# A change to a kernel

A Trainium2 kernel in raw Bass. Each change is traced through the code before it is run; then its result is given, and at the end why.

## The inputs

From the reference program:

~~~python
D_MODEL = 1024
BATCH = 1
SEQ = 256
DEPTH = 1
MOBA_HEADS = 8
HEAD_DIM = 64
MOBA_WIDTH = MOBA_HEADS * HEAD_DIM
MOBA_BLOCK = 256
MOBA_TOPK = 3
MOBA_Q_CHUNK = 32
ROPE_THETA = 500000.0
ROPE_DIM = HEAD_DIM // 4
RWKV_HEADS = 8
RWKV_WIDTH = RWKV_HEADS * HEAD_DIM
RWKV_DECAY_LORA = 64
RWKV_AAA_LORA = 64
RWKV_GATE_LORA = 128
RWKV_SHIFT_WIDTH = 3 * RWKV_WIDTH + RWKV_DECAY_LORA + RWKV_AAA_LORA + RWKV_GATE_LORA
GN_EPS = 64e-5
IN_SIZES = (MOBA_WIDTH, MOBA_WIDTH, MOBA_WIDTH, RWKV_SHIFT_WIDTH, 2 * D_MODEL)
IN_WIDTH = sum(IN_SIZES)
PEER_HEADS = 8
PEER_NKEYS = 128
PEER_EXPERTS = PEER_NKEYS * PEER_NKEYS
PEER_QDIM = 256
PEER_HALF = PEER_QDIM // 2
PEER_TOPK = 16
PEER_CHUNK = 128
RMS_EPS = 1e-6
NEG_INF = -1e30
NSA_HEADS = 8
NSA_KV_HEADS = 2
NSA_GROUP = NSA_HEADS // NSA_KV_HEADS
NSA_HEAD_DIM = 128
CMP_BLOCK = 32
CMP_STRIDE = 16
CMP_HIDDEN = 256
SEL_BLOCK = 64
SEL_TOPK = 16
WINDOW = 512
NSA_Q_BLOCK = 64
MLA_HEADS = 8
MLA_Q_RANK = 384
MLA_KV_RANK = 256
def setup_inputs(seed=0):
    out = dict(first_inputs(seed))
    for name, value in second_inputs(seed + 1).items():
        if name != "x":
            out[name + "_2"] = value
    return out
def setup_inputs(seed=0):
    import zlib
    import numpy as np
    out = dict(_drawn_inputs(seed))
    spreads = {}
    factors = {'b_ada': 3.548,
     'norm1_g': 5.045,
     'q_norm_g': 8.0,
     'k_norm_g': 8.0,
     'rwkv_w2': 6.459,
     'rwkv_k_k': 32.446,
     'rwkv_k_a': 4.026,
     'rwkv_ln_g': 22.42,
     'rwkv_ln_b': 58.282,
     'norm2_g': 3.846,
     'b_ada_2': 3.708,
     'attn_norm_2': 8.0,
     'ffn_norm_2': 14.9,
     'nsa_q_norm_2': 8.0,
     'nsa_kc_norm_2': 91.175,
     'nsa_ks_norm_2': 8.0,
     'nsa_kw_norm_2': 8.0,
     'cmp_k_pe_2': 5.174,
     'mla_cq_norm_2': 8.0,
     'mla_ckv_norm_2': 8.0,
     'mla_q_norm_2': 8.0,
     'mla_k_norm_2': 8.0,
     'b_conv_2': 33.562,
     'cmp_v_pe_2': 6.534}
    for name, (base, spread) in spreads.items():
        noise = np.random.default_rng([zlib.crc32(name.encode()), seed]).standard_normal(out[name].shape)
        drawn = base * np.exp(spread * noise) if base else spread * noise
        out[name] = __import__('jax').numpy.asarray(drawn.astype(out[name].dtype))
    for name, factor in factors.items():
        out[name] = (out[name] * factor).astype(out[name].dtype)
    return out
~~~

## The kernel

This version passes the check below. Parts that the changes do not touch are left out, as marked.

~~~python
from contextlib import ExitStack
import numpy as np
import concourse.bass as bass
from concourse import mybir
F32 = mybir.dt.float32
F32R = mybir.dt.float32r
BF16 = mybir.dt.bfloat16
I32 = mybir.dt.int32
U32 = mybir.dt.uint32
ALU = mybir.AluOpType
ACT = mybir.ActivationFunctionType
AX = mybir.AxisListType.X
# ... lines 13 to 18 left out
MH, MD = 8, 64
RN = 64
CH = 64
NCH = S // CH
PAIRS = 4
UN = PAIRS * NCH
# ... lines 25 to 34 left out
PHASES = [("w_in", 26), ("gates1", 16), ("proj", 8), ("w_out", 8), ("wq", 16), ("peer", 2 * NK),
# ... lines 36 to 43 left out
COUNT = dict(PHASES)
WIDTH = {"uq": 768, "uk": 512, "uv": 512}
COUNT.update(uk=4, uq=6, uv=4)
BESIDE = [("cmp_k", t) for t in range(8)] + [("cmp_v", t) for t in range(8)]
MIX = [tile for pair in zip([(name, t) for name in ("uk", "uq", "uv") for t in range(COUNT[name])], BESIDE)
       for tile in pair] + BESIDE[14:]
MIX_AT = {tile: FIRST["mix"] + i for i, tile in enumerate(MIX)}
RINGED = ["w_in", "gates1", "proj", "w_out", "wq", "w_in2", "uk", "uq", "uv", "late", "w_o"]
RING0 = {}
_n = 0
for _name in RINGED:
    RING0[_name] = _n
    _n += COUNT[_name]
SLOTS = 6
BANKS = 3
HSLOTS = 3
SPLIT = ["w_in", "gates1", "wq", "peer", "w_in2", "w_o", "ffn"]
# ... lines 61 to 64 left out
SKIP = {"w_in": 4, "gates1": GATE_SPLIT, "peer": EARLY}
# ... lines 66 to 81 left out
    COL[_name] = _n
    _n += _count
NCOL = _n
# ... lines 85 to 91 stand in the diff
          ("mla_cos", 256), ("mla_sin", 256), ("causal", 384), ("cmp_mask", TT * NCMP), ("cmp_valid", TT), ("fold", 30)]
def offsets(parts):
    at, n = {}, 0
# ... lines 95 to 98 left out
C1_AT, NC1 = offsets(CONST1)
S1_AT, NS1 = offsets(SELECT1)
C2_AT, NC2 = offsets(CONST2)
def shape_constants():
    p, f = np.arange(128)[:, None], np.arange(128)[None, :]
# ... lines 104 to 110 stand in the diff
    def rotation(width, half):
        r = np.zeros((128, 128))
        for base in range(0, 128, width):
            for i in range(half):
                r[base + half + i, base + i] = -1.0
                r[base + i, base + half + i] = 1.0
        return r
    row, lane = p % 32, np.arange(32)[None, :]
    sum_all = np.concatenate([np.tile(lane == r, (128, 1)) for r in range(4)], 1)
    sum_pair = np.concatenate([lane == 2 * r + p // 64 for r in range(2)], 1)
    sum_rope = np.concatenate([lane == p // 64, (lane < 2) & (p < 64)], 1)
# ... lines 122 to 128 stand in the diff
        inv = (np.float32(10000.0) ** (-np.arange(half, dtype=np.float32) * np.float32(2.0) / np.float32(width)))
        ang = np.arange(S, dtype=np.float32)[None, :] * inv.astype(np.float32)[:, None]
        ang = np.tile(ang, (128 // half, 1))
        return [np.cos(ang), np.where(p % width < half, 1.0, -1.0) * np.sin(ang)]
    t = np.arange(S).reshape(TT, 128).T[:, :, None]
    seen = (np.arange(NCMP) * CS + CB - 1)[None, None, :] <= t
    two = [-np.abs(rotation(64, 32)), sum_all, sum_rope, give_all,
           *table(128), *table(64), causal, np.where(seen, 0, NEG).reshape(128, -1), seen.any(-1),
           lane[:, :30] == row]
    cat = lambda parts: np.ascontiguousarray(np.concatenate([np.asarray(a, np.float32) for a in parts], 1))
    return cat(keep), cat(one), cat(two)
# ... lines 140 to 155 left out
def build_layer_pair(nc, a):
    with ExitStack() as ctx:
# ... lines 158 to 185 left out
        bank = [ctx.enter_context(nc.psum_tensor(f"bank{i}", [P, 512], F32)) for i in range(8)]
# ... lines 187 to 193 left out
        def over(ap, n):
            return ap.unsqueeze(1).to_broadcast([ap.shape[0], n, ap.shape[1]])
        r0, _ = region(arena, 0, [("zs", 3584), ("gates", 4096), ("g_rw", 1024), ("Pc", 1024), ("om", 1024),
                                  ("y", 1024), ("AR", 4096), ("G3", 4096), ("Tm", 1024), ("Xm", 1024), ("TTc", 1024),
                                  ("spare", 1024), ("BKV", 3072), ("state", 1024)])
        r0.update(region(arena, AFTER_WHI, [("const1", NC1)])[0])
        zs = r0["zs"].rearrange("p (m t) -> p m t", m=14)
        gates = r0["gates"].rearrange("p (m t) -> p m t", m=16)
        om = r0["om"].rearrange("p (m t) -> p m t", m=4)
        c1 = {n: r0["const1"][:, C1_AT[n]:C1_AT[n] + k] for n, k in CONST1}
        rA, _ = region(arena, 11776, [("qk", 2048), ("vtok", 1024), ("select1", NS1)])
        c1.update({n: rA["select1"][:, S1_AT[n]:S1_AT[n] + k] for n, k in SELECT1})
        rA.update(region(arena, 27136, [("crow", D), ("aring", ASLOTS * D), ("pos", 256)])[0])
# ... lines 207 to 219 left out
        Pc = r0["Pc"]
        g_rw = r0["g_rw"].rearrange("p (m t) -> p m t", m=4)
        yb = r0["y"]
        ARc = r0["AR"][:, 0:2048].rearrange("p (u k f) -> p u k f", u=UN, k=2)
        GL = r0["G3"].rearrange("p (u k f) -> p u k f", u=UN, k=4)
# ... lines 225 to 231 stand in the diff
        rP, _ = region(arena, 15872, [("yc", 1024), ("ysq", 1024), ("rt", 1024), ("rk", 1024), ("bon", 1024)])
        mix1 = r0["AR"][:, 0:2048].rearrange("p (m t) -> p m t", m=KT)
        mixt = r0["AR"][:, 2048:3072].rearrange("p (b k t) -> p b k t", b=2, k=2)
        rB, _ = region(arena, AFTER_WHI, [("crow", D)])
        rB.update(region(arena, 28160, [("aring", (BSLOTS - 1) * D)])[0])
        aringb = [rB["aring"][:, i * D:(i + 1) * D] for i in range(BSLOTS - 1)] + [r0["spare"]]
# ... lines 238 to 240 left out
        rG.update(region(arena, AFTER_WHI, [("ge", 768), ("crow2", D), ("iota", 128)])[0])
        rG.update(region(arena, AFTER_WHI + 768, [("away", 256), ("T3", 768)])[0])
        rG.update(region(arena, AFTER_WHI + 1920, [("ngate", 64)])[0])
        rG.update(region(arena, AFTER_WHI + 768, [("iotai", 128)])[0])
        spill = nc.dram_tensor("h_spill", [EARLY, P, S], F32, kind="Internal").ap()
        rG.update(region(xn_flat, 6 * S, [("half", AHALF)])[0])
# ... lines 247 to 297 left out
        att2.update(region(r2["XP"], 0, [("pt", 768), ("mx", 12), ("sm2", 24)])[0])
# ... lines 299 to 320 left out
        class Steps:
            def __init__(self, eng, s):
                self.eng, self.s, self.n = eng, s, 0
            def did(self, ins):
                ins.then_inc(self.s, 1)
                self.n += 1
                return self.n
            def settle(self):
                self.eng.wait_ge(self.s, self.n)
            def then(self, ins):
                self.did(ins)
                self.settle()
        def blocks(slot, k, width=128, at=0):
            return wring[:, slot, at + k * width:at + (k + 1) * width]
        def ring_tiles(pe, name, body, after=None):
            first, count, ring0 = FIRST[name], COUNT[name], RING0[name]
            def one(slot, bk, landing, ring_n):
# ... lines 338 to 340 left out
                body(slot, bank[bk]).then_inc(tile_done, 1)
            rounds = count // SLOTS if count >= 2 * SLOTS else 0
            n = 0
            if rounds and ring0 < BANKS:
                for u in range(SLOTS):
                    free = ring0 + u - BANKS + 1
                    one(slot_of(first + u), (ring0 + u) % BANKS, count_at(first + u), free if free > 0 else None)
                n, rounds = SLOTS, rounds - 1
            if rounds:
                with pe.Fori(0, rounds) as i:
                    for u in range(SLOTS):
                        t = first + n + u
                        one(slot_of(t), (ring0 + n + u) % BANKS, 16 * i + count_at(t),
                            SLOTS * i + (ring0 + n + u - BANKS + 1))
                n += rounds * SLOTS
            for k in range(n, count):
                one(slot_of(first + k), (ring0 + k) % BANKS, count_at(first + k), ring0 + k - BANKS + 1)
                if after:
                    after(k)
        def ring_tiles_split(pe, name, k0=None, k1=None):
            first, ring0 = FIRST[name], RING0[name]
            k0 = SKIP.get(name, 0) if k0 is None else k0
            k1 = COUNT[name] if k1 is None else k1
            def one(k, i=0):
# ... lines 365 to 369 left out
            if rounds:
                with pe.Fori(0, rounds) as i:
                    for k in range(k0, k0 + SLOTS):
                        one(k, i)
            for k in range(k0 + rounds * SLOTS, k1):
                one(k)
        def act_hi_of(act, name, k):
            n = FIRST[name] + k
            if k < COUNT[name]:
                act_hi(act, n, count_at(n), n - HSLOTS + 1)
        def lo_phase(eng, name, k0=None, k1=None):
            k0 = SKIP.get(name, 0) if k0 is None else k0
            k1 = COUNT[name] if k1 is None else k1
# ... lines 383 to 395 left out
        split_tiles = [FIRST[name] + k for name in SPLIT for k in range(SPLIT2 if name == "w_in2" else COUNT[name])
                       if k >= SKIP.get(name, 0) or (name == "peer" and k < EARLY_SPLIT and k != EARLY_PLAIN)]
        nth_split = {n: i + 1 for i, n in enumerate(split_tiles)}
        def act_hi(act, n, landing, used):
# ... lines 400 to 402 left out
            act.copy(whi[:, n % HSLOTS, :], wring[:, n % SLOTS, :]).then_inc(hi_ready, 1)
# ... lines 404 to 427 left out
        def matmul8_tokens(pe, bk, slot, norm=None, width=128):
            for b in range(TT):
                for k in range(KT):
                    if norm is not None and b == 0:
                        pe.wait_ge(xn_ready, KT * norm + k + 1)
                    mm = pe.matmul(bk[:, b * width:(b + 1) * width], xn[:, k, b * 128:(b + 1) * 128],
# ... lines 434 to 486 left out
        def x_upper(act, n, k):
            act.wait_ge(xn_ready, KT * n + k + 1)
            act.copy(xhi[:, k, :], xn[:, k, :]).then_inc(x_hi, 1)
# ... lines 490 to 587 left out
        def att_pe(pe, jobs, beside=None, between=None):
            def scores(j):
                n, bk = j["n"], score_bank(j)
# ... lines 591 to 597 left out
            def turn(j):
# ... lines 599 to 603 left out
                bk = turn_bank(j)
# ... lines 605 to 626 left out
        def att_act(act, jobs, beside=None):
# ... lines 628 to 638 left out
            def copy(j):
                n, buf = j["n"], j["buf"]
                act.wait_ge(a_turn, n + 1)
                if n >= 2:
                    act.wait_ge(a_out, n - 1)
                o = (n % 2) * 384
                if j["kind"] == "causal":
                    ins = act.copy(buf["pt"][:, o:o + 384], turn_bank(j)[:, 0:384])
                else:
                    ins = act.copy(buf["pt"][0:NCMP, o:o + 256], turn_bank(j)[0:NCMP, 0:256])
                ins.then_inc(a_pt, 1)
            turns(jobs, (2, exps), (0, copy), beside=beside)
        mix_ready, mix_hi, mix_lo = sem("mix_ready"), sem("mix_hi"), sem("mix_lo")
        def act_mix_upper(act, h):
            act.wait_ge(mix_ready, h + 1)
            act.copy(xhi[:, h, :], oA[:, h, :]).then_inc(mix_hi, 1)
# ... lines 655 to 660 left out
        def att_dve(dve, v, jobs, beside=None, outputs_first=False):
# ... lines 662 to 684 left out
            def output(j):
                if j["last"]:
                    dve.wait_ge(a_out, j["n"] + 1)
                    if j["weight"] is None:
                        dve.tensor_copy(j["out"], value_bank(j)[j["rows"], 0:S]).then_inc(a_free, 1)
# ... lines 690 to 707 left out
        all_rows, lo, hi = slice(0, 128), slice(0, 64), slice(64, 128)
        kz = rM["kz"].rearrange("p (h t) -> p h t", h=MH)
        qr = rM["qn"].rearrange("p (m t) -> p m t", m=8)
        moba_jobs = [dict(n=h, group=h, banks=MOBA_BANKS, first=True, last=True, kind="causal", scale=MD ** -0.5, gate=None, weight=None,
                          q=[qr[:, h // 2, :]], k=[kz[:, h, :]], M=128, buf=att1,
                          v=lambda b, h=h: vtok[:, b, (h // 2) * 128:(h // 2) * 128 + 128],
                          rows=(lo, hi)[h % 2], out=om[(lo, hi)[h % 2], h // 2, :], masks=dict(causal=c1["causal"]))
# ... lines 715 to 723 left out
            def tile(t):
                sp.dma_start(wring[:, t, :], a["w"][t]).then_inc(landed[t], 16)
# ... lines 726 to 740 left out
        def sp_w_in(sp):
            def tile(t):
                sp.wait_ge(tile_done, t - SLOTS + 1)
                sp.dma_start(wring[:, t % SLOTS, :], a["w"][t]).then_inc(landed[t % SLOTS], 16)
# ... lines 745 to 747 left out
            sp.dma_start(r0["const1"], a["const1"][:, 0:NC1]).then_inc(c1_loaded, 16)
# ... lines 749 to 760 left out
        def sp_layer1_out(sp):
# ... lines 762 to 765 left out
            sp.wait_ge(t_new, 10)
# ... lines 767 to 774 left out
        def sp_weights(sp, name, skip=0):
            first, count, w = FIRST[name] + skip, COUNT[name] - skip, WIDTH.get(name, D)
            def one(slot, n, freed, w=w):
# ... lines 778 to 792 left out
            def tile(n, i=0):
                sp.wait_ge(tile_done, SLOTS * i + (n - SLOTS + 1))
                sp.dma_start(wring[:, n % SLOTS, :], a["w"][SLOTS * i + n]).then_inc(landed[n % SLOTS], 16)
# ... lines 796 to 899 left out
        def act_w_in_tile(act, t):
            act_hi_of(act, "w_in", t + 2)
            tile_wait(act, "w_in", t)
            bk = bank[t % BANKS]
# ... lines 904 to 908 left out
        def act_w_in(act):
# ... lines 910 to 912 left out
            for b in range(TT):
                act.copy(vtok[:, b, :], bank[5 + b][:, :]).then_inc(ring_free, 2)
# ... lines 915 to 919 left out
            att_act(act, moba_jobs, beside=lambda t: t + ATT_TILE < COUNT["w_in"] and act_w_in_tile(act, t + ATT_TILE))
# ... lines 921 to 926 left out
        def dve_shift_start(dve, v):
            v.did(dve.memset(zraw[:, :, 0:1], 0.0))
        def dve_shift(dve, v, m):
            dve.wait_ge(ring_free, 12 + m + 1)
            v.then(dve.tensor_tensor(zs[:, m, :], zraw[:, m, 0:S], zraw[:, m, 1:S + 1], ALU.subtract))
            v.did(dve.scalar_tensor_tensor(zs[:, m, :], zs[:, m, :], col("rwkv_mu", m), zraw[:, m, 1:S + 1],
                                           ALU.mult, ALU.add))
        def dve_trig_turns(dve, v):
# ... lines 935 to 938 left out
            v.did(dve.tensor_scalar(kf, kf, 12582912.0, None, ALU.subtract))
        def dve_trig_angle(dve, v):
# ... lines 941 to 950 left out
            v.did(dve.tensor_scalar(ang, ang, float(np.float32(3.1415925)), -float(np.float32(3.1415925)),
# ... lines 952 to 964 left out
        def dve_w_in(dve, v):
# ... lines 966 to 972 left out
            def beside(t):
                if t + ATT_TILE + 1 < COUNT["w_in"]:
# ... lines 975 to 1019 left out
        def dve_moba_turned(dve, v):
            dve.wait_ge(mb_qn, 4)
            dve.wait_ge(trig, 1)
            v.then(dve.tensor_tensor(mt1.rearrange("p (m t) -> p m t", m=8), qr[:, :, :], over(rM["cos"], 8), ALU.mult))
            dve.wait_ge(head_rot, 1)
            for g in range(4):
                ins = dve.tensor_tensor(msq.rearrange("p (m t) -> p m t", m=8)[:, 2 * g:2 * g + 2, :],
                                        bank[3 + g][:, :].rearrange("p (m t) -> p m t", m=2), over(rM["sin"], 2),
# ... lines 1028 to 1031 left out
            for h, r in enumerate((lo, hi)):
                dve.tensor_tensor(kz[r, h::2, :], mt1[r, 1024:2048].rearrange("p (m t) -> p m t", m=4),
                                  msq[r, 1024:2048].rearrange("p (m t) -> p m t", m=4), ALU.add).then_inc(mb_q, 1)
        def pe_moba_sums(pe):
            pe.wait_ge(head_sq, 2)
            pe.wait_ge(c1_loaded, 32)
            for r in range(2):
                for g in range(4):
                    mm = pe.matmul(bank[3][32 * g:32 * g + 32, 0:S], c1["sum_pair"][:, 32 * r:32 * r + 32],
                                   msq[:, (2 * g + r) * S:(2 * g + r + 1) * S], start=(r == 0), stop=(r == 1))
            mm.then_inc(head_ss, 1)
        def pe_moba_give(pe):
            pe.wait_ge(head_inv, 1)
            for g in range(4):
                for r in range(2):
                    mm = pe.matmul(bank[3 + g][:, r * S:(r + 1) * S],
                                   c1["give_pair"][32 * g:32 * g + 32, 128 * r:128 * r + 128],
                                   mrt[32 * g:32 * g + 32, 0:S], start=True, stop=True)
                mm.then_inc(head_given, 1)
        def pe_moba_turn(pe):
            pe.wait_ge(mb_qn, 4)
            for g in range(4):
                mm = pe.matmul(bank[3 + g][:, :], c1["rot_moba"], mqn[:, 512 * g:512 * g + 512], start=True, stop=True)
            mm.then_inc(head_rot, 1)
        def act_moba_roots(act):
            act.wait_ge(head_ss, 1)
            act.activation(mrt[:, 0:S], bank[3][:, 0:S], ACT.Sqrt, scale=1.0 / MD, bias=col("eps")).then_inc(head_rt, 1)
            act_trig(act)
        def pe_gates1(pe, n0, n1):
            for n in range(n0, n1):
                t, k = divmod(n, KT)
                tile, r = FIRST["gates1"] + t, RING0["gates1"] + t
                if k == 0:
                    pe.wait_ge(landed[tile % SLOTS], count_at(tile))
                    pe.wait_ge(ring_free, r - BANKS + 1)
                if t >= GATE_SPLIT:
                    if k == 0:
                        pe.wait_ge(lo_ready, nth_split[tile])
                    mm = three(pe, bank[r % BANKS][:, 0:S], tile, k, xhi[:, k, :], xlo[:, k, :], k == 0, k == KT - 1)
                else:
                    mm = pe.matmul(bank[r % BANKS][:, 0:S], blocks(tile % SLOTS, k), xn[:, k, :],
                                   start=(k == 0), stop=(k == KT - 1))
                if k == KT - 1:
                    mm.then_inc(tile_done, 1)
        def act_gate_hi(act, t):
            if GATE_SPLIT <= t < COUNT["gates1"]:
                n = FIRST["gates1"] + t
                act_hi(act, n, count_at(n), None)
        def act_gates1(act, t0, t1):
            for t in range(t0, t1):
                tile_wait(act, "gates1", t)
                act.activation(gates[:, t, :], ring_bank("gates1", t)[:, 0:S], ACT.Sigmoid).then_inc(ring_free, 1)
# ... lines 1084 to 1086 left out
        bd_clear, bd_ready, u_ready, u_masked, u_copied = (sem("bd_clear"), sem("bd_ready"), sem("u_ready"),
                                                           sem("u_masked"), sem("u_copied"))
        t_init, t_x, t_xm = sem("t_init"), sem("t_x"), sem("t_xm")
        t_inc, t_added, tt_inc, t_new = sem("t_inc"), sem("t_added"), sem("tt_inc"), sem("t_new")
# ... lines 1091 to 1093 left out
        lora_wt = r0["AR"][:, 0:1536].rearrange("p (k f) -> p k f", k=3)
        four = lambda ap: ap.rearrange("p (m t) -> p m t", m=4)
        sixteen = lambda ap: ap.rearrange("p (u t) -> p u t", u=UN)
# ... lines 1097 to 1099 left out
        def pool_rwkv(pool):
# ... lines 1101 to 1103 left out
            pool.memset(sixteen(rR["rmask"])[:, :, 0:1], 0.0).then_inc(bd_clear, 1)
        quarters = lambda bk: bk[:, 0:256].rearrange("p (q f) -> p q f", q=PAIRS)
        def act_rwkv(act):
            act.wait_ge(a_free, MH)
            act.activation(lora_in_t[0:64, 0, :], zs[0:64, 12, :], ACT.Tanh)
            act.copy(lora_in_t[64:128, 0, :], zs[64:128, 12, :])
            act.activation(lora_in_t[:, 1, :], zs[:, 13, :], ACT.Sigmoid).then_inc(lora_in, 1)
            act_gates1(act, 0, 1)
# ... lines 1112 to 1124 left out
            act.copy(r0["g_rw"][:, 0:512], bank[7][:, :])
            act.copy(r0["g_rw"][:, 512:1024], bank[3][:, :]).then_inc(lora_in, 1)
# ... lines 1127 to 1130 left out
            act_gates1(act, 1, 3)
            act_gates1(act, 3, 6)
            for p in range(UN // 2):
                act.wait_ge(u_ready, p + 1)
                act.copy(BKVc[:, 2 * p:2 * p + 2, :, :],
                         bank[5 + p % 2][:, 0:384].rearrange("p (i k f) -> p i k f", i=2, k=3)).then_inc(u_copied, 1)
                if p % 2:
                    act_gate_hi(act, GATE_SPLIT + p // 2 if p < 6 else COUNT["gates1"])
# ... lines 1139 to 1145 stand in the diff
                act.copy(usb[:, :, :], quarters(bank[3])).then_inc(q_us, 1)
                if c == 2:
                    act_gates1(act, 9, 10)
                act.wait_ge(q_y, c + 1)
                yv = yb.rearrange("p (q c t) -> p q c t", q=PAIRS, c=NCH)
                act.copy(yv[:, :, c, :], quarters(bank[6 + c % 2])).then_inc(q_yc, 1)
                if c in (0, 2):
                    act_gate_hi(act, 11 + c // 2)
            act_gates1(act, 10, 11)
            act_gate_hi(act, 13)
        def dve_rwkv(dve, v):
            lw, cum, cml, av, kk, t1 = (rR[n] for n in ("lw", "cum", "cml", "av", "kk", "t1"))
            zk = zs[:, 4:8, :]
            for m in range(4):
                ins = dve.tensor_scalar(four(kk)[:, m, :], zs[:, 4 + m, :], col("rwkv_k_k", m), None, ALU.mult)
            v.then(ins)
# ... lines 1162 to 1185 left out
            dve.scalar_tensor_tensor(ARc[:, :, 0, :], sixteen(rR["Pprev"]), -1.0, sixteen(kk), ALU.mult, ALU.mult)
            dve.tensor_tensor(BKc[:, 0], sixteen(kk), sixteen(t1), ALU.mult)
# ... lines 1188 to 1233 stand in the diff
                dve.wait_ge(q_sa, c + 1)
                dve.tensor_copy(sasb[:, :, :], quarters(bank[4])).then_inc(q_sas, 1)
# ... lines 1236 to 1255 left out
        def dve_rwkv_out(dve, v):
# ... lines 1257 to 1268 left out
            for g in range(2):
                ins = dve.tensor_tensor(rP["bon"][:, 512 * g:512 * g + 512], bank[5 + g][:, :],
                                        r0["zs"][:, 2048 + 512 * g:2048 + 512 * g + 512], ALU.mult)
# ... lines 1272 to 1276 left out
                ins = dve.tensor_scalar(four(rP["yc"])[:, m, :], four(rP["yc"])[:, m, :], col("rwkv_ln_g", m),
                                        col("rwkv_ln_b", m), ALU.mult, ALU.add)
# ... lines 1279 to 1285 stand in the diff
            pe.wait_ge(lora_in, 1)
            for m in range(4):
# ... lines 1288 to 1291 left out
            pe_gates1(pe, 8, 15)
            pe.wait_ge(lora_in, 3)
            pe.wait_ge(rw_sq, 1)
            for q in range(PAIRS):
                g, r = divmod(q, 2)
                mm = pe.matmul(bank[4][32 * g:32 * g + 32, 0:S], c1["sum_pair"][:, 32 * r:32 * r + 32],
# ... lines 1298 to 1304 left out
            pe_gates1(pe, 15, 31)
            pe.wait_ge(rw_inv, 1)
            for q in range(PAIRS):
                g, r = divmod(q, 2)
                mm = pe.matmul(bank[5 + g][:, r * S:(r + 1) * S],
                               c1["give_pair"][32 * g:32 * g + 32, 128 * r:128 * r + 128],
                               rR["rtk"][32 * g:32 * g + 32, 0:S], start=True, stop=True)
            mm.then_inc(rw_given, 1)
# ... lines 1313 to 1319 stand in the diff
                bk, bt = bank[3 + p % 2], bank[5 + p % 2]
                for i in range(2):
                    u = 2 * p + i
                    for k in range(2):
                        at = 256 * i + 128 * k
                        for r in (lo, hi):
                            pe.matmul(bk[r, at:at + 128], BKc[r, k, u, :],
                                      ARc[r, u, :, :].rearrange("p k f -> p (k f)"), start=True, stop=True)
                    for k in range(3):
                        at = 192 * i + 64 * k
                        for h, r in enumerate((lo, hi)):
# ... lines 1331 to 1377 stand in the diff
                old = st[:, c % 2]
# ... lines 1379 to 1387 stand in the diff
                    if c:
                        for r in (lo, hi):
                            pe.matmul(quarter(bank[3], q, r), ARc[r, u, 0, :], old[r, q, :], start=True, stop=False)
                    for r in (lo, hi):
                        mm = pe.matmul(quarter(bank[3], q, r), G3c[r, u, 1, :], BKVc[r, u, 2, :], start=(c == 0), stop=True)
# ... lines 1393 to 1398 stand in the diff
                pe_gates1(pe, at + 1, at + 2)
                pe.wait_ge(q_sas, c + 1)
                if c + 1 < NCH:
                    for q in range(PAIRS):
                        u = us[q]
                        for r in (lo, hi):
                            pe.matmul(quarter(bank[5], q, r), BKVc[r, u, 0, :], sasb[r, q, :], start=True, stop=False)
                        for r in (lo, hi):
# ... lines 1407 to 1410 left out
                for q in range(PAIRS):
                    u, out = us[q], bank[6 + c % 2]
                    if c:
                        for r in (lo, hi):
                            pe.matmul(quarter(out, q, r), old[r, q, :], ARc[r, u, 1, :], start=True, stop=False)
                    for r in (lo, hi):
                        pe.matmul(quarter(out, q, r), sasb[r, q, :], G3c[r, u, 0, :], start=(c == 0), stop=False)
                    for r in (lo, hi):
                        mm = pe.matmul(quarter(out, q, r), BKVc[r, u, 2, :], G3c[r, u, 2, :], start=False, stop=True)
                mm.then_inc(q_y, 1)
                pe_gates1(pe, at + 2, at + 4)
            AT_END = AT_CHUNKS + 4 * NCH
# ... lines 1423 to 1430 left out
            pe_gates1(pe, AT_END, AT_END + 3)
# ... lines 1432 to 1435 left out
            pe_gates1(pe, AT_END + 3, 128)
        def act_rwkv_out(act):
            act.wait_ge(gn_ss, 2)
            for g in range(2):
                ins = act.activation(rP["rt"][:, 512 * g:512 * g + 512], bank[3 + g][:, :], ACT.Sqrt, scale=1.0 / RN,
                                     bias=col("gn_eps"))
            ins.then_inc(gn_rt, 1)
            act.wait_ge(crow_loaded, 32)
            act.activation(rB["crow"], rB["crow"], ACT.Silu).then_inc(crow_ready, 1)
            for t in range(11, COUNT["gates1"]):
                act_gates1(act, t, t + 1)
                act_gate_hi(act, t + HSLOTS)
        def pe_proj(pe):
            y4, first, ring0 = four(yb), FIRST["proj"], RING0["proj"]
            def part(m, half):
                slot, bk = slot_of(first + m), bank[(ring0 + m) % BANKS]
# ... lines 1452 to 1454 left out
                for k in range(4):
                    mm = pe.matmul(bk[:, half * S:(half + 1) * S], blocks(slot, 4 * half + k), (om, y4)[half][:, k, :],
# ... lines 1457 to 1484 left out
        raw_add1 = r0["state"][:, 256:256 + RAW1]
# ... lines 1486 to 1491 left out
        def pe_w_out(pe):
            pe.wait_ge(ring_free, RING0["w_out"])
            ring_tiles(pe, "w_out", lambda slot, bk: matmul8(pe, bk[:, 0:S], slot, mix1),
# ... lines 1495 to 1505 left out
        def dve_residual(dve, name, vec, beside=None):
# ... lines 1507 to 1513 left out
            dve.wait_ge(ring_free, RING0[name] + COUNT[name])
# ... lines 1515 to 1524 left out
        def pe_route(pe):
# ... lines 1526 to 1536 left out
            pe.wait_ge(ring_free, RING0["wq"] + COUNT["wq"])
# ... lines 1538 to 1548 left out
        def act_route(act):
            act_subk(act)
            act.wait_ge(ada_used, 6 * KT)
            def leave(t):
# ... lines 1553 to 1559 left out
                else:
                    act.copy(qp[:, t, :], ring_bank("wq", t)[:, 0:S]).then_inc(ring_free, 1)
# ... lines 1562 to 1564 left out
            for t in range(COUNT["wq"]):
# ... lines 1566 to 1569 left out
            leave(COUNT["wq"] - 1)
            act_hi_early(act, 1)
            for n in range(NR // 4):
# ... lines 1573 to 1577 left out
                act.copy(sc[:, 4 * n:4 * n + 4, :], bank[3 + n % 4][:, :].rearrange("p (r n) -> p r n", r=4))\
# ... lines 1579 to 1584 left out
            act.copy(rank1, wide(baf[:, 1, :], PK)).then_inc(rank_wide, 1)
# ... lines 1586 to 1627 left out
        def top16(dve, v, rows):
            for values, _, row, _ in rows:
                v.did(dve.max(values[:, 0:8], row))
            v.settle()
            for values, index, row, scratch in rows:
                v.did(dve.max_index(index[:, 0:8], values[:, 0:8], row))
                v.did(dve.match_replace(scratch, values[:, 0:8], row, -3e38))
            v.settle()
            for values, _, _, scratch in rows:
                v.did(dve.max(values[:, 8:16], scratch))
            v.settle()
            for values, index, _, scratch in rows:
                v.did(dve.max_index(index[:, 8:16], values[:, 8:16], scratch))
        def dve_route(dve, v):
# ... lines 1642 to 1646 left out
            v.did(dve.tensor_copy(keys.rearrange("p r h x -> p (r h x)"), rK["ti"].bitcast(U32)))
# ... lines 1648 to 1658 left out
            v.did(dve.tensor_scalar(ba[:, 0, :], rK["bi"].bitcast(U32), 4, None, ALU.logical_shift_right))
# ... lines 1660 to 1662 left out
            v.did(dve.tensor_copy(iota16, rG["iota"][:, 0:PK]))
# ... lines 1664 to 1670 left out
            v.did(dve.tensor_tensor(hit[0], hit[0], key[0], ALU.mult))
# ... lines 1672 to 1674 left out
            both = hits.rearrange("p h q x -> p (h q) x")
# ... lines 1676 to 1821 left out
        def act_peer(act):
            def hi(n, i=0):
                if n < P0 + COUNT["peer"]:
                    act_hi(act, n, 16 * i + count_at(n), 6 * i + (n - HSLOTS + 1) if n >= P0 + HSLOTS else None)
            def weigh(j, i=0):
# ... lines 1827 to 1829 left out
                act.copy(Whi[:, j % 3, :], ge[:, j % 3, :]).then_inc(w_hi, 1)
            def turn(j, i=0, free=True):
# ... lines 1832 to 1835 left out
                act.copy(ge[:, j % 3, :], bank[j % 3][:, S:2 * S]).then_inc(h_rest, 1)
# ... lines 1837 to 1864 left out
            act.wait_ge(tile_done, P0 + COUNT["peer"])
            act.copy(tok[:, 1, 512:1024], tok_accs[1][1][:, :]).then_inc(tok_ready, 1)
# ... lines 1867 to 1874 left out
        def dve_peer(dve, v):
# ... lines 1876 to 1934 left out
            dve.wait_ge(tile_done, FIRST["peer"] + COUNT["peer"])
# ... lines 1936 to 1983 left out
        def act_w_in2(act):
            def leave(k):
                tile_wait(act, "w_in2", k)
                bk = ring_bank("w_in2", k)
# ... lines 1988 to 2097 left out
        def dve_compressed_values(dve, v):
            dve.wait_ge(ring_free, RING0["w_in2"] + COUNT["w_in2"])
# ... lines 2100 to 2170 left out
        def act_compress_copy(act, i):
# ... lines 2172 to 2174 left out
            act.copy(r2["hid"][:, :], bank[6 + i][:, 0:256]).then_inc(cm_hs, 1)
# ... lines 2176 to 2276 left out
        def pe_mla(pe):
# ... lines 2278 to 2346 left out
            pe.wait_ge(ring_free, RING0["uv"] + COUNT["uv"])
# ... lines 2348 to 2496 left out
        def act_ffn(act):
            def hi(n, i):
# ... lines 2499 to 2514 left out
            def upper(f, i):
# ... lines 2516 to 2518 left out
                act.copy(Whi[:, f % 2, :], Wf[:, f % 2, :]).then_inc(f_upper, 1)
# ... lines 2520 to 2787 left out
    put("gates1", column_tiles(w_in[:, 3328:]))
# ... lines 2789 to 2824 left out
def pack_columns(x):
# ... lines 2826 to 2829 left out
    inv64[:MD // 4] = np.tile(inv, 2)
# ... lines 2831 to 2840 left out
    return np.ascontiguousarray(np.concatenate([part[n].astype(np.float32) for n, _ in COLS], 1))
# ... lines 2842 to 2869 left out
~~~

## The check

Each version is built for the chip and then run in the instruction-level simulator with its race detector on. The run must end, and the outputs must be finite and agree with the reference within bounds. A version can fail by a data race, a semaphore race, a deadlock, NaN or inf, wrong values, a read of memory that it has not written, or a refusal by the build. The simulator fills memory that was never written with NaN and refuses most reads of bytes that still belong to an earlier tile.

## Change 1, to the kernel above

~~~diff
--- before.py
+++ after.py
@@ -85,7 +85,7 @@
 KEEP = [("ident", 128), ("ones", 128), ("blk64", 128)]
 KEEP_AT = {n: 128 * i for i, (n, _) in enumerate(KEEP)}
 NKEEP = 384
-CONST1 = [("g_mask", 256), ("mL", 6 * 64), ("mT1", 64), ("id64", 64), ("causal", 384), ("rot_moba", 128)]
+CONST1 = [("g_mask", 256), ("mL", 5 * 32), ("mT1", 32), ("id32", 32), ("causal", 384), ("rot_moba", 128)]
 SELECT1 = [("sum_pair", 64), ("give_pair", 256)]
 CONST2 = [("rot_mla", 128), ("sum_all", 128), ("sum_rope", 64), ("give_all", 512),
           ("nsa_cos", 256), ("nsa_sin", 256),
@@ -104,7 +104,7 @@
     same = (p // 64) == (f // 64)
     keep = [np.eye(128), np.ones((128, 128)), same]
     strict, incl = same & (p < f), same & (p <= f)
-    level = [(p // (2 * b) == f // (2 * b)) & (p // b % 2 == 1) & (f // b % 2 == 0) for b in (1, 2, 4, 8, 16, 32)]
+    level = [(p // (2 * b) == f // (2 * b)) & (p // b % 2 == 1) & (f // b % 2 == 0) for b in (1, 2, 4, 8, 16)]
     q = np.arange(128)[:, None]
     causal = np.concatenate([np.where(np.arange(128)[None] <= q, 0, NEG),
                              np.where(np.arange(256)[None] <= q + 128, 0, NEG)], 1)
@@ -122,7 +122,8 @@
     give_all = np.concatenate([np.tile(row == r, (1, 128)) for r in range(4)], 1)
     give_pair = np.concatenate([row == 2 * r + f // 64 for r in range(2)], 1)
     both = lambda m: np.tile(m[:64, :64], (2, 1))
-    one = [*(both(m) for m in (strict, incl, strict, incl)), *(both(m) for m in level), both(level[0].T), both(np.eye(128)), causal, rotation(MD, MD // 8),
+    fourfold = lambda m: np.tile(m[:32, :32], (4, 1))
+    one = [*(both(m) for m in (strict, incl, strict, incl)), *(fourfold(m) for m in level), fourfold(level[0].T), fourfold(np.eye(128)), causal, rotation(MD, MD // 8),
            sum_pair, give_pair]
     def table(width):
         half = width // 2
@@ -225,7 +226,11 @@
         LT, G3c = GL[:, :, 0, :], GL[:, :, 1:4, :]
         BKVc = r0["BKV"].rearrange("p (u k f) -> p u k f", u=UN, k=3)
         BKc = r0["AR"][:, 2048:4096].rearrange("p (k u f) -> p k u f", k=2, u=UN)
-        Tm, Xm, TTc = (r0[name].rearrange("p (u f) -> p u f", u=UN) for name in ("Tm", "Xm", "TTc"))
+        TTc = r0["TTc"].rearrange("p (u f) -> p u f", u=UN)
+        Tm, Xm, TTm = (ap.rearrange("p (u f) -> p u f", u=UN) for ap in
+                       (r0["Tm"][:, 0:512], r0["Xm"][:, 0:512], r0["Xm"][:, 512:1024]))
+        tile32 = lambda r, b: slice(64 * r + 32 * b, 64 * r + 32 * b + 32)
+        TILES32 = [(r, b) for r in range(2) for b in range(2)]
         st = r0["state"][:, 0:512].rearrange("p (b q f) -> p b q f", b=2, q=PAIRS)
         usb = r0["state"][:, 512:768].rearrange("p (q f) -> p q f", q=PAIRS)
         sasb = r0["state"][:, 768:1024].rearrange("p (q f) -> p q f", q=PAIRS)
@@ -1139,7 +1144,11 @@
             act_gates1(act, 6, 8)
             act_gate_hi(act, 10)
             act_gates1(act, 8, 9)
-            act.wait_ge(t_new, 10)
+            act.wait_ge(t_new, 8)
+            act.wait_ge(t_x, 11)
+            act.copy(Xm[tile32(1, 1)], sixteen(bank[4][tile32(1, 1), 0:512])).then_inc(t_xm, 1)
+            for r, b in TILES32:
+                act.copy(TTc[tile32(r, b), :, 32 * b:32 * b + 32], TTm[tile32(r, b)]).then_inc(t_new, 1)
             act.dma_start(rB["crow"], a["crow"][0:1, :].to_broadcast([P, D])).then_inc(crow_loaded, 16)
             for c in range(NCH):
                 act.wait_ge(q_u, c + 1)
@@ -1188,46 +1197,56 @@
             dve.tensor_tensor(ARc[:, :, 1, :], sixteen(Pc), sixteen(r0["zs"][:, 0:1024]), ALU.mult)
             ins = dve.tensor_tensor(BKc[:, 1], sixteen(r0["zs"][:, 1024:2048]), sixteen(rR["Pinv"]), ALU.mult)
             ins.then_inc(bd_ready, 1)
-            level = lambda k: c1["mL"][:, 64 * k:64 * k + 64]
-            eight = lambda bk: bk[:, :].rearrange("p (u f) -> p u f", u=8)
+            level = lambda k: c1["mL"][:, 32 * k:32 * k + 32]
+            eight = lambda ap: ap.rearrange("p (u f) -> p u f", u=8)
             g_mask = c1["g_mask"].rearrange("p (k f) -> p k f", k=4).unsqueeze(1).to_broadcast([P, 2, 4, 64])
+            dve.wait_ge(t_x, 1)
+            v.then(dve.tensor_tensor(Tm, sixteen(bank[7][:, :]), over(level(0), UN), ALU.mult))
+            dve.tensor_tensor(Tm, Tm, over(c1["id32"], UN), ALU.add).then_inc(t_init, 1)
+            for r in range(2):
+                dve.memset(TTc[tile32(r, 1), :, 0:32], 0.0)
             for p in range(UN // 2):
                 dve.wait_ge(u_ready, p + 1)
                 dve.tensor_tensor(GL[:, 2 * p:2 * p + 2, :, :],
                                   bank[3 + p % 2][:, :].rearrange("p (i k f) -> p i k f", i=2, k=4), g_mask,
                                   ALU.mult).then_inc(u_masked, 1)
-            dve.wait_ge(u_masked, UN // 2)
-            for h in range(2):
-                s = slice(8 * h, 8 * h + 8)
-                dve.wait_ge(t_x, h + 1)
-                v.did(dve.tensor_tensor(Tm[:, s, :], eight(bank[(7, 3)[h]]), over(level(0), 8), ALU.mult))
-                v.then(dve.tensor_tensor(TTc[:, s, :], LT[:, s, :], over(c1["mT1"], 8), ALU.mult))
-                dve.tensor_tensor(Tm[:, s, :], Tm[:, s, :], over(c1["id64"], 8), ALU.add).then_inc(t_init, 1)
-                dve.tensor_tensor(TTc[:, s, :], TTc[:, s, :], over(c1["id64"], 8), ALU.add).then_inc(t_init, 1)
-            dve.wait_ge(t_init, 4)
+                if p == 2:
+                    dve.wait_ge(t_x, 2)
+                    v.then(dve.tensor_tensor(TTm, sixteen(bank[7][:, :]), over(c1["mT1"], UN), ALU.mult))
+                    dve.tensor_tensor(TTm, TTm, over(c1["id32"], UN), ALU.add).then_inc(t_init, 1)
+            dve.wait_ge(t_init, 2)
             def masked(n):
                 dve.wait_ge(t_x, 2 + n + 1)
                 s = slice(8 * (n % 2), 8 * (n % 2) + 8)
-                dve.tensor_tensor(Xm[:, s, :], eight(bank[4 - n % 2]), over(level(1 + n // 2), 8), ALU.mult).then_inc(t_xm, 1)
-            def update(n):
+                dve.tensor_tensor(Xm[:, s, :], eight(bank[4 - n % 2][:, 0:256]), over(level(1 + n // 2), 8),
+                                  ALU.mult).then_inc(t_xm, 1)
+            def add_inc(n):
+                s = slice(8 * (n % 2), 8 * (n % 2) + 8)
+                if n >= 2:
+                    dve.wait_ge(t_added, n - 1)
+                dve.wait_ge(t_inc, n + 1)
+                dve.tensor_tensor(Tm[:, s, :], Tm[:, s, :], eight(bank[4 - n % 2][:, 0:256]), ALU.add).then_inc(t_added, 1)
+            def add_tt_inc(n):
                 s = slice(8 * (n % 2), 8 * (n % 2) + 8)
                 if n >= 2:
                     dve.wait_ge(t_new, n - 1)
-                    dve.wait_ge(t_added, n - 1)
-                if n < 8:
-                    dve.wait_ge(t_inc, n + 1)
-                    dve.tensor_tensor(Tm[:, s, :], Tm[:, s, :], eight(bank[5]), ALU.add).then_inc(t_added, 1)
                 dve.wait_ge(tt_inc, n + 1)
-                dve.tensor_tensor(TTc[:, s, :], TTc[:, s, :], eight(bank[6 + n % 2]), ALU.add).then_inc(t_new, 1)
+                dve.tensor_tensor(TTm[:, s, :], TTm[:, s, :], eight(bank[6 + n % 2][:, 0:256]), ALU.add).then_inc(t_new, 1)
             masked(0)
             masked(1)
-            for n in range(0, 10, 2):
-                update(n)
-                update(n + 1)
-                if n + 2 < 10:
+            for n in range(0, 8, 2):
+                add_inc(n)
+                add_inc(n + 1)
+                add_tt_inc(n)
+                add_tt_inc(n + 1)
+                if n + 2 < 8:
                     masked(n + 2)
                     masked(n + 3)
-            dve.wait_ge(t_new, 10)
+            dve.wait_ge(t_x, 11)
+            dve.tensor_copy(Xm[tile32(0, 1)], sixteen(bank[4][tile32(0, 1), 0:512])).then_inc(t_xm, 1)
+            dve.wait_ge(tt_inc, 9)
+            for r in range(2):
+                dve.tensor_copy(TTc[tile32(r, 0), :, 32:64], sixteen(bank[6][tile32(r, 0), 0:512])).then_inc(t_new, 1)
             last = sixteen(Pc)[:, :, CH - 1:CH]
             for c in range(NCH):
                 old, new = st[:, c % 2], st[:, (c + 1) % 2]
@@ -1279,7 +1298,7 @@
             v.then(ins)
             v.then(dve.tensor_tensor(rP["yc"], rP["yc"], rP["bon"], ALU.add))
             dve.tensor_tensor(yb, rP["yc"], r0["g_rw"], ALU.mult).then_inc(rw_out, 1)
-        AT_UNITS, AT_PRODUCTS, AT_CHUNKS = 49, 61, 73
+        AT_UNITS, AT_PRODUCTS, AT_CHUNKS = 49, 53, 65
         def pe_rwkv(pe):
             pe_gates1(pe, 0, 8)
             pe.wait_ge(lora_loaded, 16)
@@ -1313,7 +1332,22 @@
             pe_gates1(pe, 31, AT_UNITS)
             vc = sixteen(r0["zs"][:, 2048:3072])
             pe.wait_ge(bd_ready, 1)
+            rows64 = (lo, hi)
+            for u in range(UN):
+                for r, b in TILES32:
+                    s = slice(32 * b, 32 * b + 32)
+                    mm = pe.matmul(bank[7][tile32(r, b), 32 * u:32 * u + 32], ARc[rows64[r], u, 0, s],
+                                   BKc[rows64[r], 0, u, s], start=True, stop=True)
+            mm.then_inc(t_x, 1)
             for p in range(UN // 2):
+                if p == 2:
+                    pe.wait_ge(t_init, 1)
+                    for u in range(UN):
+                        for r, b in TILES32:
+                            s = slice(32 * b, 32 * b + 32)
+                            mm = pe.matmul(bank[7][tile32(r, b), 32 * u:32 * u + 32], BKc[rows64[r], 0, u, s],
+                                           ARc[rows64[r], u, 0, s], start=True, stop=True)
+                    mm.then_inc(t_x, 1)
                 if p >= 2:
                     pe.wait_ge(u_masked, p - 1)
                     pe.wait_ge(u_copied, p - 1)
@@ -1331,47 +1365,55 @@
                             x = vc[r, u, :] if k == 2 else BKc[r, k, u, :]
                             mm = pe.matmul(bt[r, at:at + 64], x, ident[r, 64 * h:64 * h + 64], start=True, stop=True)
                 mm.then_inc(u_ready, 1)
-            for h in range(2):
-                if h:
-                    pe.wait_ge(u_masked, UN // 2 - 1)
-                bk = bank[(7, 3)[h]]
-                for i in range(8):
-                    u = 8 * h + i
-                    for r in (lo, hi):
-                        mm = pe.matmul(bk[r, 64 * i:64 * i + 64], ARc[r, u, 0, :], BKc[r, 0, u, :], start=True, stop=True)
-                mm.then_inc(t_x, 1)
-            def blocks64(bk, n, left, right):
+            def tiles(out, n, left, right):
                 for i in range(8):
                     u = 8 * (n % 2) + i
-                    for r in (lo, hi):
-                        mm = pe.matmul(bk[r, 64 * i:64 * i + 64], left[r, u, :], right[r, u, :], start=True, stop=True)
+                    for r, b in TILES32:
+                        rows = tile32(r, b)
+                        mm = pe.matmul(out[rows, 32 * i:32 * i + 32], left(u, r, b), right[rows, u, :],
+                                       start=True, stop=True)
                 return mm
             def product(n):
                 if n >= 2:
                     pe.wait_ge(t_added, n - 1)
-                blocks64(bank[4 - n % 2], n, LT, Tm).then_inc(t_x, 1)
-            def increments(n):
+                tiles(bank[4 - n % 2], n, lambda u, r, b: LT[tile32(r, b), u, 32 * b:32 * b + 32], Tm).then_inc(t_x, 1)
+            def increment(n):
                 pe.wait_ge(t_xm, n + 1)
                 if n >= 2:
                     pe.wait_ge(t_new, n - 1)
-                if n < 8:
-                    if n >= 1:
-                        pe.wait_ge(t_added, n)
-                    blocks64(bank[5], n, TTc, Xm).then_inc(t_inc, 1)
-                blocks64(bank[6 + n % 2], n, Xm, TTc).then_inc(tt_inc, 1)
+                tiles(bank[4 - n % 2], n, lambda u, r, b: TTm[tile32(r, b), u, :],
+                      Xm).then_inc(t_inc, 1)
+            def tt_increment(n):
+                tiles(bank[6 + n % 2], n, lambda u, r, b: Xm[tile32(r, b), u, :], TTm).then_inc(tt_inc, 1)
             pe_gates1(pe, AT_UNITS, AT_PRODUCTS)
             pe.wait_ge(u_masked, UN // 2)
             pe.wait_ge(u_copied, UN // 2)
-            pe.wait_ge(t_init, 4)
+            pe.wait_ge(t_init, 2)
             product(0)
             product(1)
-            for n in range(0, 10, 2):
-                increments(n)
-                increments(n + 1)
-                if n + 2 < 10:
+            for n in range(0, 8, 2):
+                increment(n)
+                increment(n + 1)
+                tt_increment(n)
+                tt_increment(n + 1)
+                if n + 2 < 8:
                     product(n + 2)
                     product(n + 3)
-                    pe_gates1(pe, AT_PRODUCTS + 2 * n // 2, AT_PRODUCTS + 2 * (n + 2) // 2)
+                    pe_gates1(pe, AT_PRODUCTS + n, AT_PRODUCTS + n + 2)
+            pe.wait_ge(t_added, 8)
+            for u in range(UN):
+                for r in range(2):
+                    mm = pe.matmul(bank[4][tile32(r, 1), 32 * u:32 * u + 32], LT[tile32(r, 0), u, 32:64],
+                                   Tm[tile32(r, 0), u, :], start=True, stop=True)
+            mm.then_inc(t_x, 1)
+            pe_gates1(pe, AT_PRODUCTS + 6, AT_PRODUCTS + 8)
+            pe.wait_ge(t_xm, 10)
+            pe.wait_ge(t_new, 8)
+            for u in range(UN):
+                for r in range(2):
+                    mm = pe.matmul(bank[6][tile32(r, 0), 32 * u:32 * u + 32], Xm[tile32(r, 1), u, :],
+                                   TTm[tile32(r, 1), u, :], start=True, stop=True)
+            mm.then_inc(tt_inc, 1)
             pe_gates1(pe, AT_PRODUCTS + 8, AT_CHUNKS)
             each = [(q, r) for q in range(PAIRS) for r in (lo, hi)]
             for c in range(NCH):
@@ -1379,9 +1421,7 @@
                 us = [NCH * q + c for q in range(PAIRS)]
                 at = AT_CHUNKS + 4 * c
                 quarter = lambda bk, q, r: bk[r, 64 * q:64 * q + 64]
-                if c == 0:
-                    pe.wait_ge(t_new, 10)
-                else:
+                if c:
                     pe.wait_ge(q_st, c)
                 for q in range(PAIRS):
                     u = us[q]
@@ -1393,6 +1433,8 @@
                 mm.then_inc(q_u, 1)
                 pe_gates1(pe, at, at + 1)
                 pe.wait_ge(q_us, c + 1)
+                if c == 0:
+                    pe.wait_ge(t_new, 14)
                 for q, r in each:
                     mm = pe.matmul(quarter(bank[4], q, r), TTc[r, us[q], :], usb[r, q, :], start=True, stop=True)
                 mm.then_inc(q_sa, 1)
~~~

### Trace

1. The hunks in order.
 - `CONST1`: `mL` becomes 5*32 columns, `mT1` 32, and `id64` becomes `id32`.
 - `level`: loses b=32.
 - `one`: masks are tiled four times over 32 rows.
 - Views: `Tm`, `Xm` and the new `TTm` have 512 columns each (`TTm` is the upper half of the old Xm). `TTc` is kept; `tile32` and `TILES32` are new.
 - Activation queue: waits on `t_new` 8 and `t_x` 11, copies a quarter of bank 4 into Xm (`t_xm`), then makes four TTc copies (`t_new`).
 - Vector queue: new init from bank 7, `add_inc`, `add_tt_inc`, one Xm copy, two TTc copies.
 - `AT_PRODUCTS`, `AT_CHUNKS`: 61, 73 become 53, 65.
 - PE: two init products in bank 7, 32-wide tiles in banks 3, 4, 6, 7, and two closing products in banks 4 and 6.
 - Chunk 0: the `t_new` 10 wait is replaced by `t_new` 14 before the bank 4 product.

2. Constants. The new width is 256+160+32+32+384+128 = 992. The host list gives 4*64, 5*32, 32, 32, 384, 128 in the same order, so slices and data agree. `rB["crow"]` lies over const1. Its DMA follows `t_new` 8, and on the in-order Vector queue the last mask read, `masked(7)`, precedes the eighth `t_new`. That closes.

3. Init. Does bank 7 collide? PE writes it after `bd_ready`. The Vector engine waits `t_x` 1 and reads it into Tm, with `v.then` between multiply and add. PE's second use at p=2 waits `t_init` 1, which follows that read. The Vector engine reads it again at p=2 after `t_x` 2, an increment PE issues before the p=2 units. No cycle: `t_x` 1 needs only `bd_ready`, and `t_init` 1 comes before the Vector p loop. Columns run 32*u+32, up to 512, which is one bank. The earlier bank 7 reader shown is `act.copy(r0["g_rw"][:, 0:512], bank[7][:, :])`, whose following increment is on `lora_in`. The lines that would give the exact count are partly left out.

4. Legality. Within one init or level product each (r, b) writes its own quadrant, 32*(2r+b), from one row tile, so there no two row tiles share a bank × quadrant. In the closing products the output quadrant (r,1) comes from row tile (r,0) only, and (r,0) from (r,1) only. The Trainium skill's PSUM page says different quadrants of one bank may be used at once, so the Activation read of partitions 96-127 and the Vector read of 32-63 of bank 4 do not collide.

5. Levels, first trip. `product(0)` writes bank 4 and `product(1)` bank 3. `masked(0)` waits `t_x` 3 and `masked(1)` 4. `increment(0)` waits `t_xm` 1 and overwrites bank 4, which `masked(0)` has read. `add_inc(0)` waits `t_inc` 1. `tt_increment(0)` goes to bank 6, free by `u_copied` 8, and `tt_increment(1)` to bank 7, free by `t_init` 2.
 Middle, n=4: `product(4)` waits `t_added` 3, so `add_inc(2)` has read bank 4; `increment(4)` waits `t_new` 3, so TTm half 0 is updated and bank 6 read. Xm is rewritten by `masked(4)` only after `add_tt_inc(2)` and `(3)`, that is after `tt_inc` 4.
 Last, n=6, 7: `t_x` is 10, `t_xm` 8, `t_added` 8, `t_new` 8, `tt_inc` 8. The data orders hold.

6. Algebra. `LT[tile32(r,0),u,32:64]` transposed is L10. Times T00 it gives L10·T00 at rows (r,1). Xm transposed times TTm(r,1) is (T11·L10·T00) transposed, put in `TTc[tile32(r,0), :, 32:64]`. The diagonal blocks come from TTm, and the zero block from the memset. All of TTc has a writer.

7. The closing handshake. PE: `pe.wait_ge(t_added, 8)`, bank 4 product, `t_x` 11, then `pe_gates1(pe, AT_PRODUCTS + 6, AT_PRODUCTS + 8)`, then `pe.wait_ge(t_xm, 10)`. `t_xm` stands at 8 after the levels. The Vector copy of `Xm[tile32(0, 1)]` makes one more. The tenth is the Activation copy of `Xm[tile32(1, 1)]`. Can that copy be reached? Before it on the Activation queue stand `act_gates1(act, 6, 8)`, `act_gate_hi(act, 10)` and `act_gates1(act, 8, 9)`. Each gate step opens with `tile_wait(act, "gates1", t)` and reads the ring bank that PE fills.

8. Gate counts. `t, k = divmod(n, KT)`, with 128 units for 16 tiles, so KT=8. Tile t increments `tile_done` at n = 8t+7: tile 6 at 55, tile 7 at 63, tile 8 at 71. PE before the `t_xm` 10 wait has run:
 - up to 49 (`AT_UNITS`);
 - 49 to 53;
 - 53-55, 55-57 and 57-59 inside the loop for n=0, 2, 4;
 - 59-61 after the bank 4 product.
 The last unit issued is n=60. Tile 7 still lacks units 61, 62, 63, and tile 8 is untouched. Units 61 to 65 come only in `pe_gates1(pe, AT_PRODUCTS + 8, AT_CHUNKS)`, after the `t_xm` wait.

9. Is this a count that the old constants resolve? In the old code PE ran 61 + 8 = 69 and then to 73 before chunk 0. Tile 8 (n=71) was therefore done with no wait on the Activation queue's later work. At c=2 the old `at` was 81, beyond n=79 of tile 9. So 73 was matched to `act_gates1(act, 8, 9)`, and the Activation order stays while the PE figures drop by 8. The body of `tile_wait` is left out, but a gate read that did not wait for its own tile's last matmul would be unordered with PE, and the passing code reads these banks through it.

10. The cycle. Activation: stands at the wait for tile 7 in `act_gates1(act, 6, 8)`, needing PE units 61-63. PE: stands at `t_xm` 10 with 9, needing the Activation copy after that point. The Vector engine stands at `tt_inc` 9. No other printed line increments `t_xm`. Even without the closing products, PE would reach only n=65 before `q_us` 1, short of 71 for tile 8, so the shift of 8 would block there too.

11. Remaining places. `sp.wait_ge(t_new, 10)` in `sp_layer1_out` is unchanged, while counts 9 to 14 now come from four Activation and two Vector copies that nothing orders among themselves. The wait could be met by different increments, and what follows it is left out. But counts past 8 need the Activation queue to pass tile 7 or `tt_inc` to reach 9, and neither happens. Chunk 0 dropping the early `t_new` wait is sound: bank 3 was freed by `t_added` 8, and bank 4 by `t_xm` 10.

12. Weighing. The hang between PE's `t_xm` 10 and the Activation queue's tile 7 is certain on every schedule and lies before the mixed `t_new` counts. The semaphore race at the SP wait ranks second, as it sits on increments never issued. The forecast is a deadlock.

Verdict before the run: it deadlocks (chance of passing: 3 in 100).

### Result

The version deadlocked.

~~~text
DeadlockException: Deadlock detected!
simulate(): machine quiescent with 22 timeline(s) still parked — deadlock:
  core 0 I-11439: parked on SemWait { wait: SyncWait { sync_type: semaphore, id: 188, ant_name: Some("tt_inc"), wait_mode: sem_ge_imm, wait_value: Some(9), wait_reg: None }, receive_overhead_ns: 7 }
  core 0 I-13922: parked on SemWait { wait: SyncWait { sync_type: semaphore, id: 136, ant_name: Some("hi_ready"), wait_mode: sem_ge_imm, wait_value: Some(26), wait_reg: None }, receive_overhead_ns: 35 }
[cut]
~~~

## Trying a fix

Steps 7 to 10 found this: PE's `t_xm` 10 precedes unit 63; `tt_inc` 9 is Vector's wait. `hi_ready` 26 (22 + 4) is gate tile 10's upper copy. Restoring 61, 73 and moving tile 8's exit breaks it; step 11's `sp.wait_ge` needs 14. The message is cut.

~~~diff
--- before.py
+++ after.py
@@ -769,5 +769,5 @@
                     sp.wait_ge(ada_used, 3 * KT + i - BSLOTS + 1)
                 sp.dma_start(aringb[i % BSLOTS], a["ada"][late_row(i)]).then_inc(blanded[i % BSLOTS], 16)
-            sp.wait_ge(t_new, 10)
+            sp.wait_ge(t_new, 14)
             for i in range(BSLOTS):
                 ada(i)
@@ -1143,6 +1143,4 @@
                     act_gate_hi(act, GATE_SPLIT + p // 2 if p < 6 else COUNT["gates1"])
             act_gates1(act, 6, 8)
-            act_gate_hi(act, 10)
-            act_gates1(act, 8, 9)
             act.wait_ge(t_new, 8)
             act.wait_ge(t_x, 11)
@@ -1150,4 +1148,6 @@
             for r, b in TILES32:
                 act.copy(TTc[tile32(r, b), :, 32 * b:32 * b + 32], TTm[tile32(r, b)]).then_inc(t_new, 1)
+            act_gate_hi(act, 10)
+            act_gates1(act, 8, 9)
             act.dma_start(rB["crow"], a["crow"][0:1, :].to_broadcast([P, D])).then_inc(crow_loaded, 16)
             for c in range(NCH):
@@ -1299,5 +1299,5 @@
             v.then(dve.tensor_tensor(rP["yc"], rP["yc"], rP["bon"], ALU.add))
             dve.tensor_tensor(yb, rP["yc"], r0["g_rw"], ALU.mult).then_inc(rw_out, 1)
-        AT_UNITS, AT_PRODUCTS, AT_CHUNKS = 49, 53, 65
+        AT_UNITS, AT_PRODUCTS, AT_CHUNKS = 49, 61, 73
         def pe_rwkv(pe):
             pe_gates1(pe, 0, 8)
~~~

PE now issues units through 68 before `t_xm` 10, so tile 7 (unit 63) lets the Activation copies run. Tile 8 leaves after them, once units 69 to 72 follow. Tile 9 is again complete before chunk 2. SP counts all fourteen `t_new` increments; its later wait could hold back a left-out load, but likely none that PE needs first. Hidden address reuse remains the chief risk. Chance of passing: 77 in 100.

The patched version passed the check.

The run confirms that the patch cures the hang (the patched version was not run on a chip). It gives up the lowered offsets 53 and 65. "`sp.wait_ge` needs 14" is too strict. At 8 every later increment is ordered after the eight counted, so 8 has no semaphore race. The lines that the wait guards are partly left out, so 14 may add more order than needed. "(22 + 4)" rests on the left-out value of `GATE_SPLIT`. PE's wait and the Activation queue's are not among the two waits that the message prints; they come from the code. No further place to mend shows.

## Why change 1 failed

The rule comes from the code's in-order queues and counts: a queue may drain a tile before a copy that PE awaits only if PE issues that tile's last unit before its wait. Before the change, PE's waits through `t_new` 10 needed none of the Activation work behind tile 8, and unit 71 preceded `q_us` 1. A chip (not run) would hang too; the Trainium skill on hangs names unsatisfiable semaphore waits as a cause.

The trace in hindsight. Steps 7, 8 and 10 decided it, and their tile ends 55, 63 and 71 hold, as do step 9's 69, 73 and 81. Step 7's "Each gate step opens with `tile_wait`" is too wide: `act_gate_hi` calls `act_hi` instead.

Step 8's "Units 61 to 65" includes one too many: that range ends at unit 64.

Step 11's "nothing orders among themselves" is too wide: the four Activation copies are in order on their queue and the two Vector copies on theirs; only the order between the two queues is open. The race at the SP wait in steps 11 and 12 does not hold: before it SP has waited for `tile_done` 36, gate tile 9, whose unit 79 PE issues only after its own `t_new` 14. Step 9 rested on the left-out body of `tile_wait`; step 3's earlier use of bank 7 rested partly on left-out lines, and the patched run reports no fault there.

To carry over. When a change lowers the unit offsets at which PE interleaves side work, or adds a PE wait on another queue, recount for each drain on that queue whether its tile's last unit is issued before the wait that needs the queue's later work.
